# A change to a kernel

A Trainium2 kernel in raw Bass. Each change is traced through the code before it is run; then its result is given, and at the end why.

## The inputs

From the reference program:

~~~python
D_MODEL = 1024
BATCH = 1
SEQ = 512
DEPTH = 2
CTX_LEN = 256
GRID_W = 64
MIX_WIDTH = D_MODEL
GLA_HEADS = 4
GLA_DV = MIX_WIDTH // 2 // GLA_HEADS
GLA_DK = GLA_DV // 2
GLA_RANK = 16
GLA_TAU = 16.0
GLA_CHUNK = 64
GLA_K_W = GLA_HEADS * GLA_DK
GLA_V_W = GLA_HEADS * GLA_DV
FOURIER_GROUPS = 4
FOURIER_WIDTH = MIX_WIDTH // 4
CONV_GROUPS = 4
CONV_WIDTH = MIX_WIDTH - GLA_V_W - FOURIER_WIDTH
CONV_K = 3
FFN_HIDDEN = -(-8 * D_MODEL // (3 * 256)) * 256
RMS_EPS = 1e-6
N_MOD = 6
STATE_COLS = GLA_K_W + GLA_V_W + 2 * GLA_RANK
IN_COLS = STATE_COLS + GLA_K_W + GLA_V_W + FOURIER_WIDTH + 3 * CONV_WIDTH
STATE_SPLITS = [GLA_K_W, GLA_K_W + GLA_V_W, GLA_K_W + GLA_V_W + GLA_RANK]
kernel_name = "hybrid_gla_fourier_conv_dit_block"
_drawn_inputs = setup_inputs
def setup_inputs(seed: int = 0) -> dict:
    key = jax.random.key(seed)
    ks = jax.random.split(key, 24)
    f32 = jnp.float32
    D = D_MODEL
    def nrm(k, shape, scale):
        return jax.random.normal(k, shape, f32) * scale
    def gain(k, shape):
        return 1.0 + 0.05 * jax.random.normal(k, shape, f32)
    return {
        "x": nrm(ks[0], (BATCH, SEQ, D), 1.0),
        "c": nrm(ks[1], (BATCH, D), 1.0),
        "ctx": nrm(ks[2], (BATCH, CTX_LEN, D), 1.0),
        "c_ctx": nrm(ks[3], (D,), 1.0),
        "w_mod": nrm(ks[4], (DEPTH, D, N_MOD * D), 0.5 * D ** -0.5),
        "b_mod": nrm(ks[5], (DEPTH, N_MOD * D), 0.02),
        "g_mix_pre": gain(ks[6], (DEPTH, D)),
        "g_mix_post": gain(ks[7], (DEPTH, D)),
        "g_ffn_pre": gain(ks[8], (DEPTH, D)),
        "g_ffn_post": gain(ks[9], (DEPTH, D)),
        "w_in": nrm(ks[10], (DEPTH, D, IN_COLS), D ** -0.5),
        "w_dec_f": nrm(ks[11], (DEPTH, GLA_RANK, GLA_K_W), GLA_RANK ** -0.5),
        "b_dec_f": nrm(ks[12], (DEPTH, GLA_K_W), 0.1),
        "w_dec_b": nrm(ks[13], (DEPTH, GLA_RANK, GLA_K_W), GLA_RANK ** -0.5),
        "b_dec_b": nrm(ks[14], (DEPTH, GLA_K_W), 0.1),
        "gla_norm_w": gain(ks[15], (DEPTH, GLA_V_W)),
        "conv_w": nrm(ks[16], (DEPTH, CONV_K, CONV_WIDTH), CONV_K ** -0.5),
        "conv_b": nrm(ks[17], (DEPTH, CONV_WIDTH), 0.02),
        "w_out": nrm(ks[18], (DEPTH, MIX_WIDTH, D), MIX_WIDTH ** -0.5),
        "w_ffn_in": nrm(ks[19], (DEPTH, D, 2 * FFN_HIDDEN), D ** -0.5),
        "w_ffn_out": nrm(ks[20], (DEPTH, FFN_HIDDEN, D), FFN_HIDDEN ** -0.5),
    }
def setup_inputs(seed=0):
    import zlib
    import numpy as np
    out = dict(_drawn_inputs(seed))
    spreads = {}
    factors = {'ctx': 2.79,
     'c_ctx': 4.06,
     'g_mix_post': 3.214,
     'g_ffn_post': 3.18,
     'b_dec_f': 4.914,
     'b_dec_b': 4.862,
     'gla_norm_w': 5.357,
     'conv_b': 8.0}
    for name, (base, spread) in spreads.items():
        noise = np.random.default_rng([zlib.crc32(name.encode()), seed]).standard_normal(out[name].shape)
        drawn = base * np.exp(spread * noise) if base else spread * noise
        out[name] = __import__('jax').numpy.asarray(drawn.astype(out[name].dtype))
    for name, factor in factors.items():
        out[name] = (out[name] * factor).astype(out[name].dtype)
    return out
~~~

## The kernel

This version passes the check below. Parts that the changes do not touch are left out, as marked.

~~~python
import itertools
from contextlib import ExitStack
import numpy as np
import concourse.bass as bass
from concourse import mybir
from concourse.alu_op_type import AluOpType as ALU
F32 = mybir.dt.float32
F32R = mybir.dt.float32r
I32 = mybir.dt.int32
ACT = mybir.ActivationFunctionType
P = 128
DEPTH, D, SEQ, CTX = 2, 1024, 512, 256
TOK = SEQ + CTX
KT = D // P
TT_ALL, TT_LAT = TOK // P, SEQ // P
HEADS, DK, DV, RANK, CHUNK = 4, 64, 128, 16, 64
HID = 2816 // P
BLOCKS = (8, 8, 6)
# ... lines 19 to 26 left out
W_IN = ([("lr", 0, C_LR)] + [("k", j, j * P) for j in range(2)] + [("v", j, KW + j * P) for j in range(4)]
        + [("r", j, C_R + j * P) for j in range(4)] + [("q", j, C_Q + j * P) for j in range(2)]
        + [("f", j, C_F + j * P) for j in range(2)] + [("c", j, C_C + j * P) for j in range(2)]
        + [("u", j, C_U + j * P) for j in range(2)] + [("b", j, C_B + j * P) for j in range(2)])
STATE_NAMES = ("lr", "k", "v")
# ... lines 32 to 38 stand in the diff
HALF = TOK // 2
LOW_P, LOW_S = (0, 1, 2, 5, 6), (3, 4)
WHOLE = {0: (1, 1), 1: (1, 2), 6: (2, 2)}
READ_ACT, READ_DVE = (0, 3), (1, 2, 4, 5, 6)
def fast_pairs(b):
    first = sum(BLOCKS[:b])
    return range(max(first, FAST), first + BLOCKS[b])
def normal_pairs(L, b):
    first = sum(BLOCKS[:b])
# ... lines 48 to 50 left out
def build_order():
    modk = lambda L, g, ks: order.extend(("modk", L, g, k) for k in ks)
    order = [("pos", 0)]
# ... lines 54 to 60 left out
    def tail(L, w):
# ... lines 62 to 120 left out
        else:
# ... lines 122 to 139 left out
            if more:
# ... lines 141 to 155 left out
                order.extend(("head", L, w, j, 1) for j in range(4))
            else:
# ... lines 158 to 160 left out
                late(7)
                take(7)
                order.append(("mean", L, w, 1))
                steps("res", 1, (0, 2, 4, 6, 1, 3, 5, 7))
# ... lines 165 to 178 stand in the diff
            if 4 <= x <= 9:
                order.append(("turn", L, t.pop(0)))
            if x >= 8:
                if s:
# ... lines 183 to 190 stand in the diff
            order.append(("dstate", L, d.pop(0)))
        tiles = tiles_of(L)
        for tt in tiles:
            order.append(("four", L, tt))
# ... lines 195 to 198 left out
        for a, tt in enumerate(tiles):
# ... lines 200 to 224 left out
ORDER = build_order()
def chunks_of(e):
    kind, L = e[0], e[1]
# ... lines 228 to 244 left out
def tokens(L, name=None):
# ... lines 246 to 257 left out
FOUR_UNITS = ("N1", "N0", "G0", "G1")
FULL = ("z", "turn", "suffix", "dstate", "four", "gate", "score", "o", "msq", "mean")
class Plan:
    def __init__(self):
        self.n0, self.full, self.before, self.acc = {}, {}, {}, {}
        n, used, kinds, copies, acc = 0, dict.fromkeys(("A0", "A1", "N0", "N1", "G0", "G1"), 0), {}, {}, 0
        g = 0
        for e in ORDER:
            kind, L = e[0], e[1]
            self.n0[e] = n
# ... lines 268 to 274 stand in the diff
                units = [f"A{acc % 2}"]
                self.acc[e] = acc % 2
                acc += 1
            elif kind in ("z", "turn", "four"):
                if kind == "turn":
                    units = ["G0", "G1"]
                elif kind == "four":
                    units = [FOUR_UNITS[tiles_of(L).index(e[2]) % 4]]
                else:
                    units = [f"G{g % 2}"]
                    g += 1
            elif kind == "suffix":
                units = ["N1"]
            elif kind == "dstate":
                units = ["G0", "G1"]
            elif kind == "gate":
                units = [f"G{e[3]}"]
            elif kind == "dft" and e[2] == 0:
                units = ["A0", "A1"]
            elif kind == "score":
                units = ["N0", "N1"]
            elif kind == "o":
                units = [f"A{self.tile_turn(L, e[2])}"]
            elif kind == "wout":
                units = []
# ... lines 300 to 312 left out
            elif kind == "late":
                units = [f"A{e[3] % 2}"]
            elif kind == "mean" or kind == "sq" and e[4] == 0:
                units = ["G0" if kind == "sq" and e[1:4] == (1, 1, 1) else "G1" if kind == "sq" and e[3] == 0 else f"N{e[3]}"]
# ... lines 317 to 322 left out
            if fk:
                kinds[fk] = kinds.get(fk, 0) + 1
                self.full[e] = kinds[fk]
        self.total = n
    @staticmethod
    def tile_turn(L, tt):
        return tiles_of(L).index(tt) % 2
PLAN = Plan()
# ... lines 331 to 336 stand in the diff
IN_PSUM = (("rstd", 0, 0, 0), ("mean", 0, 0, 0), ("mean", 0, 1, 0), ("mean", 1, 0, 0), ("mean", 1, 0, 1), ("mean", 1, 1, 0), ("mean", 1, 1, 1),
           ("rstd", 0, 1, 0), ("rstd", 1, 0, 0), ("rstd", 1, 1, 0))
RSTD = {e: i + 1 for i, e in enumerate(x for x in ORDER if x[0] in ("mean", "rstd"))}
LOWS = {e: i + 1 for own in (True, False)
        for i, e in enumerate(x for x in ORDER if x[0] == "nrm" and (x[4] in LOW_V) == own)}
# ... lines 342 to 353 left out
TWICE = {(0, 1): PLAN.n0[("ffn_out", 0, 2)], (1, 0): PLAN.n0[("wout", 1)], (1, 1): PLAN.n0[("ffn_out", 1, 2)]}
KEPT = {n + RING + j: (L, j) for (L, _), n in TWICE.items() for j in range(4)}
FIRST_FFN = PLAN.n0[("ffn_in", 0, 0, 0)]
def replaced(n):
    return n - 2 * RING if n - RING in KEPT else n - RING
def apart(p):
    return PIECES[p][:3] == ("modk", 1, 2) and 2 <= PIECES[p][3] < 6
def piece_before(p):
    if apart(p):
# ... lines 363 to 374 stand in the diff
        def sem(name):
            return ctx.enter_context(nc.semaphore(name))
        first = ExitStack()
        with first:
# ... lines 379 to 381 left out
        raw = sb("raw", [P, RAW, 1024])
# ... lines 383 to 396 left out
        ident = sb("ident", [P, P])
# ... lines 398 to 406 left out
        mraw = sb("mraw", [P, 2, MW])
        mrow = sb("mrow", [P, 512])
        modT = sb("modT", [P, 48, 2])
# ... lines 410 to 452 left out
        with mix:
# ... lines 454 to 458 left out
            S = sb("S", [P, 2, 12, 2, DV], stack=mix)
            r_s = sb("r_s", [P, 4, TOK], stack=mix)
            early, late = ExitStack(), ExitStack()
            with early:
# ... lines 463 to 467 left out
                bg = sb("bg", [P, 2, TOK], stack=early)
# ... lines 469 to 477 left out
            return ctx.enter_context(nc.psum_tensor(name, [P, n], F32))
        A = [ps("A0", 1024), ps("A1", 1024)]
        N = ps("N", 1024)
        G = [ps("G0", 512), ps("G1", 512)]
# ... lines 482 to 487 stand in the diff
        full = {k: sem(f"full_{k}") for k in FULL}
        one_in, ident_in = sem("one_in"), sem("ident_in")
        par_in, consts_in, x_in, ctx_in, wd_in = (
            sem("par_in"), sem("consts_in"), sem("x_in"), sem("ctx_in"), sem("wd_in"))
        x_kept, x_back, out_sent = sem("x_kept"), sem("x_back"), sem("out_sent")
        eps_set = sem("eps_set")
        csil_zero, csil_ready = sem("csil_zero"), sem("csil_ready")
        lr_ones = sem("lr_ones")
        zneg_ready, zln_ready, ku_ready = sem("zneg_ready"), sem("zln_ready"), sem("ku_ready")
        ab_hi, four_f, four_hi, four_lo = sem("ab_hi"), sem("four_f"), sem("four_hi"), sem("four_lo")
        conv_f, conv_hi, conv_ready = sem("conv_f"), sem("conv_hi"), sem("conv_ready")
        qk_ready, r_scaled = sem("qk_ready"), sem("r_scaled")
        osq_ready, orstd_ready, yg_ready, yhi_ready, ylo_ready = (
            sem("osq_ready"), sem("orstd_ready"), sem("yg_ready"), sem("yhi_ready"), sem("ylo_ready"))
        ssq_ready, rstd_ready, xnew_ready, sq_ready, sq_used = (
            sem("ssq_ready"), sem("rstd_ready"), sem("xnew_ready"), sem("sq_ready"), sem("sq_used"))
        haff_ready, hhi_ready = sem("haff_ready"), sem("hhi_ready")
        yn_ready, rstd_copied, half_done = sem("yn_ready"), sem("rstd_copied"), sem("half_done")
        hlo_ready_p, hlo_ready_v = sem("hlo_ready_p"), sem("hlo_ready_v")
        pair_in, sums_ready, f_hi, f_lo, f_used = (
            [sem(f"pair_in{j}") for j in range(2)], sem("sums_ready"), sem("f_hi"), sem("f_lo"), sem("f_used"))
        f_lo_v, f_got, f_sum, f_step = sem("f_lo_v"), sem("f_got"), sem("f_sum"), sem("f_step")
        f_silu, f_gated = sem("f_silu"), sem("f_gated")
        t_sum, t_hi, t_lo, t1_moved, h_whole = sem("t_sum"), sem("t_hi"), sem("t_lo"), sem("t1_moved"), sem("h_whole")
        coef_step, mrow_ready, mod_turned = sem("coef_step"), sem("mrow_ready"), sem("mod_turned")
        ghi_ready, g_ready = sem("ghi_ready"), sem("g_ready")
        dve_step, act_step = sem("dve_step"), sem("act_step")
        def col(L, at, n=1):
            return par[:, L * PCOLS + at:L * PCOLS + at + n]
# ... lines 517 to 540 left out
        def read_out(eng, e):
            for u, before in PLAN.before[e]:
                eng.wait_ge(free[u], before + 1)
        def proj(L, name, j):
# ... lines 545 to 551 left out
        def sum_bank(e):
            at = PLAN.before[e if e[0] == "mean" else ("sq",) + e[1:4] + (0,)][0][0]
            t0, t1, _ = span(e)
            return {"N0": N[:, 0:t1 - t0], "N1": N[:, 512:512 + t1 - t0], "G0": G[0][:, 0:t1 - t0],
                    "G1": G[1][:, 0:t1 - t0]}[at]
        def rstd_at(e):
            t0, t1, _ = span(e)
# ... lines 559 to 563 left out
        def scaled(e, j):
            t0, t1, _ = span(e)
            return ((N, G[1]) if e[3] else A)[j % 2][:, 0:t1 - t0]
        affine = {k: (N[:, 0:SEQ], A[1][:, 0:SEQ])[i % 2] for i, k in enumerate(LOW_V)}
# ... lines 568 to 575 stand in the diff
            return raw0[:, p - 2, :] if 2 <= p < KT else mraw[:, p % 2, :]
        def piece_in(p):
            if apart(p):
                return apart_in[PIECES[p][3] - 2], 16
            if 2 <= p < KT:
                return first_in[p - 2], 16
            return mod_in[p % 2], 16 * (1 + sum(1 for q in range(p % 2, p, 2) if not apart(q) and not 2 <= q < KT))
# ... lines 583 to 616 left out
        def f_weight(t, q, pos):
            s, cols = ring_half(q, pos)
# ... lines 619 to 643 left out
        part, up = mrow[:, 0:HALF], ssq[:, 0:TOK]
# ... lines 645 to 647 left out
        def _(sp):
            sp.dma_start(par[:, :], cols).then_inc(par_in, 16)
            sp.dma_start(one_d[:, :], wide[:, 256:384]).then_inc(one_in, 16)
            def piece(p):
# ... lines 652 to 657 stand in the diff
            sp.dma_start(posc[:, :, :], pos_col).then_inc(x_in, 16)
            sp.dma_start(x[:, :, 0:SEQ], xT[:, :, 0:SEQ]).then_inc(x_in, 16)
            for p in range(KT):
                if p == X_PIECES:
                    sp.dma_start(x[:, :, SEQ:TOK], xT[:, :, SEQ:TOK]).then_inc(ctx_in, 16)
                    sp.dma_start(ident[:, :], wide[:, 512:640]).then_inc(ident_in, 16)
                piece(p)
            def pair_read(q):
                sp.wait_ge(f_lo, 5 * (q + 1))
                sp.wait_ge(sums_ready, 4 * (q + 1))
            def pair(q):
                if q > 1:
                    pair_read(q - 2)
                if q % 2 == 0:
                    for j in range(2):
                        sp.dma_start(raw[:, j, :], pairs[q, :, j, :]).then_inc(pair_in[0], 16)
                else:
                    if q == 1:
                        sp.wait_ge(mod_used, PIECE[("modk", 1, 0, KT - 1)] + 1)
# ... lines 677 to 687 stand in the diff
                    if n == n_out(b):
                        sp.wait_ge(lo_done, n)
                        for m in fast_pairs(b):
                            if m == fast_pairs(b)[1]:
                                sp.wait_ge(chunk_used, n)
                            pair(m - FAST)
                        pair_read(fast_pairs(b)[-2] - FAST)
                if n == FIRST_FFN + RING + 1:
                    sp.wait_ge(xnew_ready, KT + RES[("res", 0, 0, 1, KT - 1)])
                    for s in range(0, KT, 4):
                        sp.dma_start(x_keep[:, s:s + 4, :], x[:, s:s + 4, :]).then_inc(x_kept, 16)
                if n == RAW:
                    sp.wait_ge(xnew_ready, KT)
                    sp.wait_ge(ctx_in, 16)
                    for k in range(0, KT, 2):
                        sp.dma_start(x_keep[:, k:k + 2, :], x[:, k:k + 2, :]).then_inc(x_kept, 16)
                if n >= RAW:
                    sp.wait_ge(lo_done, n - RAW + 1)
                sp.dma_start(raw[:, n % RAW, 0:WIDTH[n]], stream[n, :, 0:WIDTH[n]]).then_inc(raw_in[n % RAW], 16)
                if n == RING - 1:
                    sp.dma_start(wd[:, :], wdec[:, 0, :]).then_inc(wd_in, 16)
                    for dst, src in ((mask, masks), (mat, mats), (chan, wide[:, 0:256]), (one_v, wide[:, 384:512])):
                        sp.dma_start(dst[:], src).then_inc(consts_in, 16)
        @block.gpsimd
        def _(pool):
            done = [0]
            pool.wait_ge(coef_step, 1)
# ... lines 715 to 733 left out
            for e in ORDER:
# ... lines 735 to 739 left out
                if e[0] == "fold":
                    low_until(PLAN.n0[("wout", e[1])])
                    T = tokens(e[1])
# ... lines 743 to 765 left out
        def _(pe):
            def unit_free(e):
                for u, before in PLAN.before[e]:
                    if before:
                        pe.wait_ge(free[u], before)
            def split_matmul(dst, n, ranges, k, src, first, last):
                (wh, wl), (hi, lo) = k_tile(n, k), src
                for a, b, p in ((wh, hi, 0), (wh, lo, 1), (wl, hi, 2)):
                    for t0, t1, at in ranges:
                        m = pe.matmul(dst[:, at:at + t1 - t0], a, b[:, k, t0:t1], start=(first and p == 0),
                                      stop=(last and p == 2))
                return m
            def project(dst, n, ranges, src, K=KT, ready=None, first=0):
                for i in range(K):
                    k = (first + i) % K
                    if ready:
                        ready(k)
                    m = split_matmul(dst, n, ranges, k, src, i == 0, i == K - 1)
# ... lines 784 to 790 stand in the diff
                pe.wait_ge(*piece_in(p))
                for j in range(4):
                    mm = pe.matmul(dst[32 * j:32 * j + 32, 0:512], csil[:, k, :], piece_at(p)[:, 512 * j:512 * j + 512],
                                   start=(k == 0), stop=(k == KT - 1))
                mm.then_inc(mod_used, 1)
            def own_part(e, s):
                t0, t1, _ = parts(e)[s]
                return [(t0, t1, t0)]
            H = (h_hi, h_lo)
            for e in ORDER:
                kind, L = e[0], e[1]
                n0 = PLAN.n0[e]
                if kind == "modk":
                    modulate(e)
                elif kind == "mturn":
                    if MTURN[e] == 1:
# ... lines 807 to 813 stand in the diff
                    if e[2] < 2:
                        continue
                    unit_free(e)
                    lo_wait(pe, n0)
                    project(A[PLAN.acc[e]], n0, in_banks(tokens(L, name)), H).then_inc(chunk_used, 1)
                elif kind == "head":
                    w, j, s = e[2:]
                    to = ("ffn_in", L, 0, 0) if w == 0 else ("proj", L + 1, j)
# ... lines 822 to 824 left out
                    dst = A[j % 2][:, own] if w == 0 else A[PLAN.acc[to]]
# ... lines 826 to 833 left out
                    m = project(dst, n, own_part(("nrm",) + pre, s), H, ready=lambda k: h_wait(pe, *pre, s, k))
                    if s == len(parts(("nrm",) + pre)) - 1:
                        m.then_inc(chunk_used, 1)
                elif kind == "late":
# ... lines 838 to 841 left out
                    dst = A[e[3] % 2][:, SEQ // 2:] if L else A[e[3] % 2]
                    project(dst, n, own_part(e, 1), src, K=K).then_inc(chunk_used, 1)
# ... lines 844 to 895 left out
                elif kind == "dft":
# ... lines 897 to 906 left out
                    for ch in range(2):
                        for a, tt in enumerate(tts):
                            for part in range(2):
                                at = 512 * part + (HALF_SEQ if ctx_part else 0)
                                dst = A[ch][:, at:at + w]
# ... lines 912 to 993 left out
                elif kind == "fast":
                    moving = [h_block(0, 0), h_block(1, 0), t_block(2), h_block(0, 1), t_block(3), h_block(1, 1), t_block(4)]
                    def product(q, pos):
                        m = in_block(q, pos)
                        u = BANK_UNIT[m % 8]
                        before = divmod(7 * q + pos - 8, 7)
# ... lines 1000 to 1005 left out
                        dst = bank(q, pos)
# ... lines 1007 to 1011 left out
                        for k in range(4):
                            cols = slice(k * P, (k + 1) * P)
# ... lines 1014 to 1048 left out
                elif kind == "mean":
                    unit_free(e)
                    t0, t1, _ = span(e)
# ... lines 1052 to 1058 left out
                elif kind == "sq":
                    s, k = e[3:]
                    t0, t1, _ = span(e)
# ... lines 1062 to 1067 left out
        def _(act):
            steps = [0]
            def link(ins):
                steps[0] += 1
                ins.then_inc(act_step, 1)
                act.wait_ge(act_step, steps[0])
            def high(n, i=None, per=4, width=None):
# ... lines 1075 to 1083 left out
                if n >= RING:
                    before = replaced(n) + 1
# ... lines 1086 to 1119 left out
            def fast_pair(b, q, last):
# ... lines 1121 to 1143 left out
                act.activation(up[:, hi_half], bank(q, 3), ACT.Copy).then_inc(f_got, 1)
# ... lines 1145 to 1151 left out
                act.activation(sil[:, 0:TOK], sil[:, 0:TOK], ACT.Silu).then_inc(f_silu, 1)
# ... lines 1153 to 1165 left out
                act.activation(g_hi[:, gp:gp + 1, :], sqb[:, 0:1, :], ACT.Copy).then_inc(ghi_ready, 1)
            for e in ORDER:
                kind, L = e[0], e[1]
                n0, nc_ = PLAN.n0[e], len(chunks_of(e))
                if kind == "modk":
                    if e[3] == KT - 1:
                        at = MTURN[("mturn", L, e[2])]
# ... lines 1173 to 1179 stand in the diff
                elif kind == "proj":
                    name, j, _ = W_IN[e[2]]
# ... lines 1182 to 1187 stand in the diff
                    src = A[PLAN.acc[e]]
                    act.wait_ge(chunk_used, n0 + 1)
                    if name == "lr":
                        half = lambda t, r: t[64 * r:64 * r + 32, 0:T].rearrange("p (a c t) -> p c a t", c=2, t=P)[:, r, :, :]
                        act.activation(half(lrT, 0), half(src, 0), ACT.Copy)
                        act.activation(half(lrT, 1), half(src, 1), ACT.Copy).then_inc(free[f"A{PLAN.acc[e]}"], 1)
                        high(n0 + RING)
                        act.preload_act_table_set(LN_SET)
                        continue
                    dst = {"k": kT[:, j % 2, 0:T], "v": (vst if j < 2 else cgz)[:, j % 2, 0:T], "q": qT[:, j % 2, 0:T],
                           "f": uF[:, j % 2, 0:T], "c": cgz[:, j % 2, 0:T], "b": bg[:, j % 2, 0:T], "r": r_s[:, j, 0:T]}[name]
                    src = src[:, 0:T]
                    if e[2] > 1:
                        dst, src = by_bank(dst, T), out_banks(PLAN.acc[e], T)
# ... lines 1202 to 1210 left out
                elif kind == "z":
# ... lines 1212 to 1215 left out
                    act.activation(zs[:, b, :], zs[:, b, :], ACT.Ln, bias=1.0).then_inc(zln_ready, 1)
                    if L == 0 and e[2] % 2:
                        high(n0 - 1 + RING)
                elif kind == "turn":
                    j = e[2]
                    act.wait_ge(full["turn"], PLAN.full[e])
                    dst = ktok[:, :, j * P:(j + 1) * P] if j < 2 else vtok[:, :, (j - 2) * P:(j - 1) * P]
                    for half, (a, b) in enumerate(((0, 4), (4, 6))):
                        m = act.activation(dst[:, a:b, :], G[half][:, 0:(b - a) * P].rearrange("p (a b) -> p a b", b=P), ACT.Copy)
                        m.then_inc(free[f"G{half}"], 1)
# ... lines 1226 to 1302 left out
                elif kind == "ffn_in" and L == 0:
                    act.preload_act_table_set("silu_and_others")
                    for q in range(FAST):
# ... lines 1306 to 1314 left out
                        if q == 0:
                            act.wait_ge(hlo_ready_v, LOWS[("nrm", 0, 1, 1, LOW_V[-1])])
                            for k in LOW_V:
                                for t0, t1, v in segments(TOK)[1:]:
                                    act.activation(y[:, k, t0:t1], y[:, k, t0:t1], ACT.Identity,
                                                   bias=coef[:, 0, 3, k, v:v + 1]).then_inc(h_whole, 1)
# ... lines 1321 to 1334 left out
                elif kind == "ffn_in":
                    T, nb = tokens(L), BLOCKS[e[2]]
# ... lines 1337 to 1383 left out
                elif kind == "sq":
                    s, k = e[3:]
                    t0, t1, _ = span(e)
# ... lines 1387 to 1398 left out
                elif kind == "nrm":
                    k, (t0, t1, v) = e[4], span(e)
                    act.wait_ge(haff_ready, NRM[e])
                    dst = h_hi if k in LOW_V else y
# ... lines 1403 to 1407 left out
                    if e[1:4] == (0, 1, 0) and k in LOW_V:
                        act.activation(y[:, k, t0:t1], affine_at(e), ACT.Identity,
                                       bias=coef[:, L, 3, k, v:v + 1]).then_inc(h_whole, 1)
# ... lines 1411 to 1413 left out
                elif kind == "keep":
                    s = e[2]
                    t0, t1, _ = parts(("nrm", L, 0))[s]
                    act.wait_ge(xnew_ready, KT + RES[("res", 0, 1, s, KT - 1)])
                    for k in range(0, KT, 4):
                        act.dma_start(x_keep[:, k:k + 4, t0:t1], x[:, k:k + 4, t0:t1]).then_inc(x_kept, 16)
                elif kind == "send":
                    s = e[1]
                    t0, t1, _ = parts(("res", 1, 1))[s]
# ... lines 1423 to 1428 left out
        def _(dve):
            steps = [0]
            def link(ins):
                steps[0] += 1
                ins.then_inc(dve_step, 1)
                dve.wait_ge(dve_step, steps[0])
            marks = itertools.count()
            def marked(done):
                m = next(marks)
                dve.memset(mark[:, m:m + 1], 0.0).then_inc(done, 1)
            dve.memset(eps[:, :], EPS).then_inc(eps_set, 1)
            dve.memset(csil[:, :, :], 0.0).then_inc(csil_zero, 1)
# ... lines 1441 to 1454 stand in the diff
                            gain = col(L, PG + KT * {1: 0, 2: 1, 4: 2, 5: 3}[w], KT)
                            m = dve.scalar_tensor_tensor(coef[:, L, w, :, v], src[:, :, v], 1.0 if w % 3 == 1 else 0.0,
                                                         gain, ALU.add, ALU.mult)
                m.then_inc(coef_step, 1)
# ... lines 1459 to 1477 left out
            def first_sums(b, step):
                q = fast_pairs(b)[0] - FAST
                dve.wait_ge(chunk_used, n_out(b) - 2 + step)
# ... lines 1481 to 1493 left out
            def fast_pair(b, q, last):
# ... lines 1495 to 1507 left out
                dve.tensor_tensor(part, part, bank(q, 2), ALU.add).then_inc(f_sum, 1)
# ... lines 1509 to 1516 left out
                dve.tensor_tensor(part, part, bank(q, 4), ALU.add).then_inc(f_sum, 1)
# ... lines 1518 to 1524 left out
                dve.tensor_tensor(sil[:, hi_half], sil[:, hi_half], bank(q, 5), ALU.add).then_inc(f_sum, 1)
# ... lines 1526 to 1529 left out
                dve.tensor_tensor(up[:, lo_half], part, bank(q, 6), ALU.add).then_inc(f_sum, 1)
                dve.wait_ge(f_silu, q + 1)
                dve.wait_ge(f_sum, summed(q, 6))
                dve.tensor_tensor(sil[:, 0:TOK], sil[:, 0:TOK], up, ALU.mult).then_inc(f_gated, 1)
# ... lines 1534 to 1536 left out
            for e in ORDER:
                kind, L = e[0], e[1]
                n0 = PLAN.n0[e]
                if kind == "pos":
                    dve.wait_ge(x_in, 48)
                    for k in range(KT):
                        p = posr[:, k, :].rearrange("p (r c) -> p r c", c=1).to_broadcast([P, 8, 64]) if k < 4 else \
                            posc[:, k - 4:k - 3, :].to_broadcast([P, 8, 64])
# ... lines 1545 to 1556 stand in the diff
                    if e[2] == 0:
                        dve.wait_ge(x_kept, X_KEPT[L])
                        dve.memset(lrT[32:33, :], 1.0)
                        dve.memset(lrT[96:97, :], 1.0).then_inc(lr_ones, 1)
                        dve.memset(S[:, 0, 8, :, :], 0.0)
                        link(dve.memset(S[:, 1, 11, :, :], 0.0))
                    if name == "r":
                        read_out(dve, e)
                        dve.tensor_scalar(r_s[:, j, 0:T], r_s[:, j, 0:T], col(L, PGN + j), None, ALU.mult).then_inc(r_scaled, 1)
                    if name == "u":
                        read_out(dve, proj(L, "c", j))
                        dve.wait_ge(chunk_used, n0 + 1)
# ... lines 1569 to 1571 left out
                    if name == "b":
# ... lines 1573 to 1581 left out
                        dve.tensor_tensor(bg[:, j, 0:T], bg[:, j, 0:T], cv[:, 0:T], ALU.mult).then_inc(conv_f, 1)
                elif kind == "z":
# ... lines 1584 to 1590 left out
                    m.then_inc(free[PLAN.before[e][0][0]], 1)
# ... lines 1592 to 1623 left out
                elif kind == "dft":
                    T = tokens(L)
# ... lines 1626 to 1635 left out
                elif kind == "fold":
                    for ch in range(2):
                        u, before = PLAN.before[("dft", L, 0)][ch]
# ... lines 1639 to 1693 left out
                elif kind in ("wout", "ffn_out"):
                    last = kind == "wout" or e[2] == 2
                    add = kind == "ffn_out" and e[2] > 0
                    t0, t1, _ = parts(e)[0] if last else (0, tokens(L), 0)
# ... lines 1698 to 1729 left out
                elif kind == "take":
                    w, m = e[2:]
                    t0, t1, _ = parts(e)[1]
# ... lines 1733 to 1785 left out
                elif kind == "ffn_in":
                    T, nb = tokens(L), BLOCKS[e[2]]
# ... lines 1788 to 1826 left out
                elif kind == "nrm":
# ... lines 1828 to 1844 left out
                    if k == KT - 1 and at in IN_PSUM:
# ... lines 1846 to 1848 left out
                        before = ("mean", L, w - 1, 0) if w else ("mean", L - 1, 1, 0)
                        if before in IN_PSUM:
                            marked(free["N0"])
def stream_layout(a):
# ... lines 1853 to 1858 left out
    def tile(w, k0, K, m):
        return w[k0 * P:(k0 + K) * P, m:m + P].reshape(K, P, -1).transpose(1, 0, 2)
    for e in ORDER:
        for i, c in enumerate(chunks_of(e)):
            dst = out[PLAN.n0[e] + i]
# ... lines 1864 to 1877 left out
def pair_layout(a):
    out = np.zeros((HID - FAST, P, 2, KT, P), np.float32)
    for q, p in enumerate(range(FAST, HID)):
# ... lines 1881 to 1883 left out
    return out.reshape(HID - FAST, P, 2, KT * P)
def mod_layout(a):
    out = np.zeros((len(PIECES), P, 4, 4, P), np.float32)
    for (_, L, g, k), dst in zip(PIECES, out):
# ... lines 1888 to 1893 stand in the diff
    s_, t_ = t[:, None] % CHUNK, t[None, :] % CHUNK
    half = CHUNK // 2
    before, after = same & (s_ <= t_), same & (s_ >= t_)
    mats = [before, before * 1.0 - (same & (s_ < half)), after, after * 1.0 - (same & (s_ >= half)),
            same & (s_ > t_), same & (s_ < t_), np.stack([t < CHUNK, t >= CHUNK], 1)]
    mats = np.concatenate([m.astype(np.float32) for m in mats], 1) / 16.0
    masks = np.stack([before, after], 1).astype(np.int32)
    a = 2 * np.pi * (np.outer(np.arange(64), np.arange(64)) % 64) / 64
# ... lines 1902 to 1906 left out
    wide = np.concatenate([chan, np.full((P, P), 1.0 / D), np.full((P, P), 1.0 / DV), np.eye(P)], 1)
# ... lines 1908 to 1916 left out
def kernel(**inputs):
# ... lines 1918 to 1922 left out
    masks, mats, wide, pos = constants()
    column = lambda v: v.reshape(-1, P).T
    cols = []
    for L in range(DEPTH):
        cols += [column(a[k][L]) for k in ("b_mod", "g_mix_pre", "g_mix_post", "g_ffn_pre", "g_ffn_post", "conv_w",
                                           "conv_b", "gla_norm_w")]
    cols += [column(a["c"][0]), column(a["c_ctx"])]
    wdec = _np.zeros((97, DEPTH, 512), _np.float32)
    for L in range(DEPTH):
        wdec[0:16, L, 0:256], wdec[32, L, 0:256] = a["w_dec_f"][L], a["b_dec_f"][L]
        wdec[16:32, L, 256:512], wdec[32, L, 256:512] = a["w_dec_b"][L], a["b_dec_b"][L]
    wdec[64:97] = wdec[0:33]
    arrays = {
# ... lines 1936 to 1941 stand in the diff
        "cols": _np.concatenate(cols, 1),
        "wdec": wdec,
        "masks": masks,
        "mats": mats,
        "wide": wide,
    }
    arrays = {k: _np.ascontiguousarray(v) for k, v in arrays.items()}
    nc = _bacc.Bacc("TRN2", target_bir_lowering=False, num_devices=1, dynamic_dma_scratch_size=1024)
    args = [nc.dram_tensor(k, v.shape, _mybir.dt.from_np(v.dtype), kind="ExternalInput").ap() for k, v in arrays.items()]
    args.append(nc.dram_tensor("x_keep", (P, KT, TOK), F32, kind="Internal").ap())
# ... lines 1952 to 1956 left out
~~~

## The check

Each version is built for the chip and then run in the instruction-level simulator with its race detector on. The run must end, and the outputs must be finite and agree with the reference within bounds. A version can fail by a data race, a semaphore race, a deadlock, NaN or inf, wrong values, a read of memory that it has not written, or a refusal by the build. The simulator fills memory that was never written with NaN and refuses most reads of bytes that still belong to an earlier tile.

## Change 1, to the kernel above

~~~diff
--- before.py
+++ after.py
@@ -32,7 +32,9 @@
 RAW, RING = 2, 4
 STEPS = [(0, 4), (1, 5), (0, 5), (1, 4), (0, 0), (1, 3), (0, 1), (1, 2), (0, 2), (1, 1), (0, 3), (1, 0)]
 GROUPS, MW = 3, 2048
-MOD_UNIT = {(0, 0): "G0", (0, 1): "N0", (0, 2): "N0", (1, 0): "G0", (1, 1): "N0", (1, 2): "G0"}
+DOTS = {0: dict([(x, 3) for x in range(4, 8)] + [(x, 2) for x in range(8, 18)]),
+        1: dict([(x, 2) for x in range(4, 8)] + [(x, 1) for x in range(8, 16)])}
+DOT_GROUPS = {0: (1, 2), 1: (1,)}
 X_PIECES = 2
 PB, PG, PCW, PCB, PGN, PCOLS = 0, 48, 80, 86, 88, 92
 FAST = 4
@@ -165,14 +167,9 @@
                 order.append(("send", 1))
     for L in range(DEPTH):
         z, t, s, d = list(range(TT_ALL)), list(range(6)), list(range(12)), list(range(12))
+        m = [16 * g + i for g in DOT_GROUPS[L] for i in range(16)]
         for x, (name, j, _) in enumerate(W_IN):
             order.append(("proj", L, x))
-            if 3 <= x < 3 + KT:
-                modk(L, 1, (x - 3,))
-            if x == 3 + KT:
-                order.append(("mturn", L, 1))
-            if L == 0 and 4 + KT <= x < 4 + 2 * KT:
-                modk(L, 2, (x - 4 - KT,))
             if 1 <= x <= 3:
                 order.append(("z", L, z.pop(0)))
                 order.append(("z", L, z.pop(0)))
@@ -183,8 +180,10 @@
                     order.append(("suffix", L, s.pop(0)))
                 if x >= 9 and d:
                     order.append(("dstate", L, d.pop(0)))
-        if L == 0:
-            order.append(("mturn", 0, 2))
+            for _ in range(DOTS[L].get(x, 0)):
+                order.append(("dot", L, m.pop(0)))
+            if x == max(DOTS[L]):
+                order.extend(("mcoef", L, g) for g in DOT_GROUPS[L])
         while d:
             if s:
                 order.append(("suffix", L, s.pop(0)))
@@ -268,7 +267,7 @@
             n += len(chunks_of(e))
             units = []
             if kind == "modk" and e[3] == 0:
-                units = [MOD_UNIT[e[1:3]]]
+                units = ["G0"]
             elif kind == "proj":
                 if e[2] == 0:
                     acc = 0
@@ -331,6 +330,10 @@
 PIECES = [e for e in ORDER if e[0] == "modk"]
 PIECE = {e: i for i, e in enumerate(PIECES)}
 MTURN = {e: i + 1 for i, e in enumerate(x for x in ORDER if x[0] == "mturn")}
+COEF = {e: i + 1 for i, e in enumerate(x for x in ORDER if x[0] in ("mturn", "mcoef"))}
+TILES = [e for e in ORDER if e[0] == "dot"]
+TILE = {e: i for i, e in enumerate(TILES)}
+L0_TILES = sum(DOTS[0].values())
 LOW_V = (0, 3, 5, 7)
 SQ, NRM, RES = ({e: i + 1 for i, e in enumerate(x for x in ORDER if x[0] == kind)} for kind in ("sq", "nrm", "res"))
 YN = {e: i + 1 for i, e in enumerate(x for x in ORDER if x[:4] == ("res", 1, 1, 1) and x[4] % 2)}
@@ -363,12 +366,19 @@
         return PLAN.n0[("wout", 1)] + KT
     if PIECES[p][:3] == ("modk", 1, 2) and PIECES[p][3] >= 6:
         return PLAN.n0[("wout", 1)] + KT
-    if PIECES[p][1:3] == (1, 1) and PIECES[p][3] < 2:
-        return PLAN.n0[("proj", 1, 0)] + RING
+    if PIECES[p][1:3] == (1, 0) and PIECES[p][3] < 2:
+        return PLAN.n0[("proj", 0, 19)] + RAW + RING - 1
+    if PIECES[p][1:3] == (1, 2) and PIECES[p][3] < 2:
+        return PLAN.n0[("proj", 1, 17)] + RAW + RING - 1
     if PIECES[p][1:] == (1, 0, 7):
         return PLAN.n0[("late", 0, 0, 0)] + 11
     return PLAN.n0[PIECES[p - 2]] + RAW + RING - 1
-def bass_hybrid_block(nc: bass.Bass, stream, pairs, modw, xT, pos_row, pos_col, cols, wdec, masks, mats, wide, x_keep, out):
+def tile_before(t):
+    L = TILES[t][1]
+    if t - (L0_TILES if L else 0) < 2:
+        return PLAN.n0[("proj", 1, 0)] + RING if L else PLAN.n0[("proj", 0, 1)] + RAW + RING - 1
+    return PLAN.n0[TILES[t - 2]] + RAW + RING - 1
+def bass_hybrid_block(nc: bass.Bass, stream, pairs, modw, modv, vecs, xT, pos_row, pos_col, cols, wdec, masks, mats, wide, x_keep, out):
     with ExitStack() as ctx:
         def sb(name, shape, dt=F32, stack=None):
             return (stack or ctx).enter_context(nc.sbuf_tensor(name, shape, dt))
@@ -482,6 +492,8 @@
         first_in = [sem(f"first_in{j}") for j in range(KT - 2)]
         apart_in = [sem(f"apart_in{j}") for j in range(4)]
         mod_in, mod_used = [sem(f"mod_in{j}") for j in range(2)], sem("mod_used")
+        vec_in, vec_silu = sem("vec_in"), sem("vec_silu")
+        tile_in, tile_used = [sem(f"tile_in{j}") for j in range(2)], sem("tile_used")
         raw_in = [sem(f"raw_in{j}") for j in range(RAW)]
         hi_done, lo_done, chunk_used = sem("hi_done"), sem("lo_done"), sem("chunk_used")
         free = {u: sem(f"free_{u}") for u in ("A0", "A1", "N0", "N1", "G0", "G1")}
@@ -568,8 +580,10 @@
         def affine_at(e):
             t0, t1, _ = span(e)
             return affine[e[4]][:, 0:t1 - t0] if ("rstd",) + e[1:4] in IN_PSUM and e[4] in LOW_V else y[:, e[4], t0:t1]
-        def mod_bank(L, g):
-            return G[0] if MOD_UNIT[L, g] == "G0" else N
+        def tile_at(t):
+            return mraw[:, 0, 1024 * (t % 2):1024 * (t % 2) + 1024]
+        def vec_at(v):
+            return mraw[:, 1, 1024 * v:1024 * v + 1024]
         def piece_at(p):
             if apart(p):
                 return piece_apart[PIECES[p][3] - 2]
@@ -652,6 +666,7 @@
                 if apart(p):
                     sp.wait_ge(ylo_ready, 6 + len(tiles_of(1)))
                 elif p >= KT:
+                    sp.wait_ge(tile_used, L0_TILES if PIECES[p][2] == 0 else len(TILES))
                     sp.wait_ge(mod_used, max(q for q in range(p) if q % 2 == p % 2 and not apart(q) and not 2 <= q < KT) + 1)
                 sp.dma_start(piece_at(p), modw[p]).then_inc(piece_in(p)[0], 16)
             sp.dma_start(posr[:, :, :], pos_row).then_inc(x_in, 16)
@@ -677,11 +692,22 @@
                     sp.dma_start(m_flat[:, 2 * H4:2 * H4 + 1024], pairs[q, :, 0, :]).then_inc(pair_in[1], 16)
                     for j in (1, 2):
                         sp.dma_start(A_raw(q, 2, j), pairs[q, :, 1, 512 * (j - 1):512 * j]).then_inc(pair_in[1], 16)
-            p = KT
+            def tile(t):
+                if t in (0, L0_TILES):
+                    if t:
+                        sp.wait_ge(chunk_used, TWICE[0, 1] + KT)
+                    sp.wait_ge(mod_used, PIECE[("modk", 1 if t else 0, 0, KT - 1)] + 1)
+                    nv = 1 if t else 2
+                    sp.dma_start(mraw[:, 1, 0:1024 * nv], vecs[:, 0:1024 * nv].to_broadcast([P, 1024 * nv])).then_inc(vec_in, 16)
+                if t > 1:
+                    sp.wait_ge(tile_used, t - 1)
+                sp.dma_start(tile_at(t), modv[t]).then_inc(tile_in[t % 2], 16)
+            p, t = KT, 0
             for n in range(N_CHUNKS):
+                while t < len(TILES) and tile_before(t) <= n:
+                    tile(t)
+                    t += 1
                 while p < len(PIECES) and piece_before(p) <= n:
-                    if PIECES[p] == ("modk", 1, 1, 0):
-                        sp.wait_ge(chunk_used, TWICE[0, 1] + KT)
                     piece(p)
                     p += 1
                 for b in range(len(BLOCKS)):
@@ -784,7 +810,7 @@
                 return m
             def modulate(e):
                 _, L, g, k = e
-                p, dst = PIECE[e], mod_bank(L, g)
+                p, dst = PIECE[e], G[0]
                 unit_free(e)
                 if p == 0:
                     pe.wait_ge(csil_ready, 1)
@@ -807,7 +833,7 @@
                         pe.wait_ge(ident_in, 16)
                     pe.wait_ge(mrow_ready, MTURN[e])
                     for b in range(4):
-                        mm = pe.transpose(mod_bank(L, e[2])[:, b * P:(b + 1) * P], mrow[:, b * P:(b + 1) * P], ident[:, :])
+                        mm = pe.transpose(G[0][:, b * P:(b + 1) * P], mrow[:, b * P:(b + 1) * P], ident[:, :])
                     mm.then_inc(mod_turned, 1)
                 elif kind == "proj":
                     name, j, _ = W_IN[e[2]]
@@ -1173,7 +1199,7 @@
                         act.wait_ge(mod_used, PIECE[e] + 1)
                         if at > 1:
                             act.wait_ge(mod_turned, at - 1)
-                        act.activation(mrow[:, :], mod_bank(L, e[2])[:, 0:512], ACT.Copy).then_inc(mrow_ready, 1)
+                        act.activation(mrow[:, :], G[0][:, 0:512], ACT.Copy).then_inc(mrow_ready, 1)
                 elif e == ("mturn", 0, 0):
                     for j in range(RAW):
                         high(j)
@@ -1182,6 +1208,12 @@
                     T = tokens(L, name)
                     if e[2] == 0:
                         act.wait_ge(x_kept, X_KEPT[L])
+                    if e[2] == min(DOTS[L]):
+                        vec = mraw[:, 1, 0:1024 if L else 2048]
+                        act.wait_ge(vec_in, 16 * (L + 1))
+                        act.activation(vec, vec, ACT.Silu).then_inc(vec_silu, 1)
+                    if L == 0 and (name, j) == ("b", 0):
+                        act.wait_ge(tile_used, L0_TILES)
                     if name == "u":
                         high(n0 + RING)
                         continue
@@ -1441,14 +1473,14 @@
             dve.memset(coef[:, 0, 0, 0, :], 0.0).then_inc(g_ready, 1)
             def gather(L, g):
                 a, b = 16 * g, 16 * g + 16
-                src = mod_bank(L, g)[:, 0:512].rearrange("p (m r) -> p m r", r=32)
+                src = G[0][:, 0:512].rearrange("p (m r) -> p m r", r=32)
                 for v in range(2):
                     m = dve.tensor_tensor(modT[:, a:b, v], src[:, :, v], col(L, PB + a, b - a), ALU.add)
                 return m
             def coefficients(L, a, b):
                 for w in range(a // KT, b // KT):
                     src = modT[:, w * KT:(w + 1) * KT, :]
-                    for v in range(2):
+                    for v in range(1 if L and w > 1 else 2):
                         if w % 3 == 0:
                             m = dve.tensor_copy(coef[:, L, w, :, v], src[:, :, v])
                         else:
@@ -1545,12 +1577,33 @@
                         xk = x[:, k, 0:SEQ].rearrange("p (r c) -> p r c", r=8)
                         dve.tensor_tensor(xk, xk, p, ALU.add).then_inc(xnew_ready, 1)
                 elif kind == "mturn":
-                    g, unit = e[2], MOD_UNIT[e[1:]]
+                    g = e[2]
                     dve.wait_ge(mod_turned, MTURN[e])
-                    gather(L, g).then_inc(free[unit], 1)
-                    dve.wait_ge(free[unit], PLAN.before[("modk", L, g, 0)][0][1] + 1)
+                    gather(L, g).then_inc(free["G0"], 1)
+                    dve.wait_ge(free["G0"], PLAN.before[("modk", L, g, 0)][0][1] + 1)
                     coefficients(L, 16 * g, 16 * g + 16)
-                    dve.wait_ge(coef_step, MTURN[e])
+                    dve.wait_ge(coef_step, COEF[e])
+                elif kind == "dot":
+                    t, m = TILE[e], e[2]
+                    if t in (0, L0_TILES):
+                        dve.wait_ge(vec_silu, L + 1)
+                    dve.wait_ge(tile_in[t % 2], 16 * (t // 2 + 1))
+                    if L == 0:
+                        if t:
+                            dve.wait_ge(tile_used, t)
+                        unused = bg[:, :, :].rearrange("p a b -> p (a b)")[:, 0:1024]
+                        dve.scalar_tensor_tensor(unused, tile_at(t), 1.0, vec_at(0), ALU.mult, ALU.mult,
+                                                 accum_out=modT[:, m, 0:1])
+                    dve.scalar_tensor_tensor(tile_at(t), tile_at(t), 1.0, vec_at(1 - L), ALU.mult, ALU.mult,
+                                             accum_out=modT[:, m, 1 - L:2 - L]).then_inc(tile_used, 1)
+                elif kind == "mcoef":
+                    a, b = 16 * e[2], 16 * e[2] + 16
+                    dve.wait_ge(tile_used, TILE[("dot", L, b - 1)] + 1)
+                    for v in range(2 - L):
+                        bias = dve.tensor_tensor(modT[:, a:b, v], modT[:, a:b, v], col(L, PB + a, b - a), ALU.add)
+                    link(bias)
+                    coefficients(L, a, b)
+                    dve.wait_ge(coef_step, COEF[e])
                 elif kind == "proj":
                     name, j, _ = W_IN[e[2]]
                     T = tokens(L, name)
@@ -1888,6 +1941,8 @@
         w = a["w_mod"][L][k * P:(k + 1) * P, MW * g:MW * (g + 1)].reshape(P, 4, 4, P)
         dst[...] = w.transpose(0, 2, 1, 3)
     return out.reshape(len(PIECES), P, MW)
+def dot_layout(a):
+    return np.stack([a["w_mod"][L][:, m * P:(m + 1) * P].T for _, L, m in TILES])
 def constants():
     t = np.arange(P)
     same = (t[:, None] // CHUNK) == (t[None, :] // CHUNK)
@@ -1936,6 +1991,8 @@
         "stream": stream_layout(a),
         "pairs": pair_layout(a),
         "modw": mod_layout(a),
+        "modv": dot_layout(a),
+        "vecs": _np.concatenate([a["c"][0], a["c_ctx"]])[None],
         "xT": _np.concatenate([feature_major(a["x"][0]), feature_major(a["ctx"][0])], 2),
         "pos_row": feature_major(pos[::64, 0:D // 2]),
         "pos_col": feature_major(pos[0:64, D // 2:]),
~~~

### Trace

1. The diff, in order.
   - `MOD_UNIT` goes; `DOTS` and `DOT_GROUPS` arrive.
   - `build_order` drops modk (0,1), (0,2), (1,1) and adds `dot` and `mcoef`.
   - Plan puts every remaining modk group in G0.
   - New tables are `COEF`, `TILES`, `TILE` and `L0_TILES`; `piece_before` is revised and `tile_before` is new.
   - Semaphores `vec_in`, `vec_silu`, `tile_in[2]`, `tile_used` are added.
   - `tile_at` and `vec_at` cut `mraw`.
   - SP gains `tile(t)` and a `tile_used` wait in `piece`.
   - PE and ACT use `G[0]`; ACT gains a Silu and a wait before bg.
   - DVE gains `dot` and `mcoef`, and coefficients skips v=1 for L=1, w>1.
   - The host adds `modv` and `vecs`.

2. Counts. `DOTS[0]`: x=4..7 give 12 and x=8..17 give 20, so 32 = 2 groups × 16. `DOTS[1]`: 8 + 8 = 16 = one group. The list `m` is neither overdrawn nor left over. `L0_TILES`=32 and len(TILES)=48. `mcoef` comes at x=17 and x=15, after the last dot of each layer.

3. Does the arithmetic match the mod columns? `modv[t]` is `w_mod[L][:, m*P:(m+1)*P].T`, shape [128,1024], partition = output feature. `vecs` is c then c_ctx. For L=0, `vec_at(0)` feeds `modT[:, m, 0:1]` and `vec_at(1-0)` feeds column 1. For L=1, `vec_at(0)` feeds `modT[:, m, 0:1]`. The bias `col(L, PB + a, b - a)` is the one gather used. The operands match, given that `accum_out` sums the products; the Trainium skill does not say which reduction this form uses, so that remains a risk.

4. Is L=1, v=1 missed? Group 1 covers w=2,3 and group 2 covers w=4,5; both skip v=1. Group 0 of layer 1 (w=0,1) keeps both. Layer 1 sends only latent results: the context is needed only for its state projections, which use w=0,1. Some span lines are left out, but what is printed does not ask for the skipped values.

5. `mraw` occupancy. Pieces 0 and 1 fill slots 0 and 1; pieces 2..7 sit in raw0. `tile(0)` waits `mod_used` ≥ 8, so those bytes are consumed. Tiles take slot 0 in halves [0,1024) and [1024,2048); vectors take slot 1, 2048 columns. Piece 8 = (1,0,0) waits `tile_used` ≥ 32, after every vector and tile read. Piece 16 = (1,2,0) waits for 48. Tile 32 waits `mod_used` for (1,0,7) and `chunk_used` ≥ `TWICE[0, 1] + KT`, the wait that used to guard (1,1,0). The odd pairs in `m_flat` are hence over. All handovers have a wait.

6. DMA semaphore arithmetic. Tile t waits `tile_used` ≥ t-1, meaning dots 0..t-2 are complete, so the reused half is free. Dot t waits `tile_in[t % 2]` ≥ 16*(t//2+1): t=0 gives 16, t=2 gives 32, t=47 gives 384. Tile t+2 is never in flight with tile t, so the skill page's mixed-completion hazard (DMA: why a DMA increments by 16) does not arise. `vec_in` is 16 then 32, and the second DMA is issued after the first was consumed. For pieces, p=8 waits 32 on `mod_in[0]` and p=22 waits 16*7, with prior parity pieces 0,8,10,12,14,16.

7. Is the vector ready? ACT waits `vec_in` 16*(L+1) at x=4, does Silu in place and increments `vec_silu`; dots 0 and 32 wait L+1. The L=1 vector DMA follows `tile_used` 32 through the (1,0) pieces and their `mod_used`. Producer precedes reader.

8. The scratch `unused` in bg: `[P, 2, TOK]` holds 1536 elements, and 1024 are used. Does it share bytes with posr, posc or raw0? Dot 0 follows DVE's wait for `x_kept` at proj 0, whose DMAs SP issues only after `xnew_ready` ≥ KT, so the `pos` reads are finished; and `tile_in` follows `mod_used` ≥ 8 on SP, so raw0 readers are finished. The real bg writer is ACT at ("b",0), x=19, which waits `tile_used` ≥ 32. Successive scratch writes are separated by the `tile_used` ≥ t wait. L=1 does not use the scratch.

9. Within one dot for L=0, the second op overwrites `tile_at(t)` after the first reads it. The skill's VectorE page describes a start-to-start gap that is no visibility fence for read-after-write; here the relation is write-after-read in a strict FIFO engine, both streaming the same pattern, so the later write likely trails the earlier read, though no wait orders the two. The second op does not read the first's outputs. `mcoef` waits `tile_used` for `b - 1`, then `link(bias)`, then coefficients, then `COEF`; read-after-write is covered.

10. Deadlock, first trips. Take layer 0 as one chunk per proj. Tiles 0,1 go at n=6, where SP needs only lo_done ≥ 4. ACT stops at proj 4 for `vec_in`, which is already issued. Tiles 2,3,4 are released at n=10; chunk 9 needed lo_done ≥ 8, which needs chunk 3 used and ACT at proj 3. That does not need DVE past x=4. Tile 4 waits for dot 2, loaded just before it. Tile 5 goes at n=11, needing chunk 4 used; DVE meets it at x=5.

11. Middle and last trips. Tile 14 (x=9) goes at n=14 and waits dot 12 at x=8. Tiles 30,31 go at n=22; the chunk before them needs lo_done ≥ 20, so chunk 15 used and ACT at proj 15, while DVE waits at x=17. In layer 1, tile 47 goes at base+19 and needs chunk 12 used, DVE at x=15. Pieces (1,2,0..1) go at base+22 and wait for 48, with tile 47 already issued. Pieces (1,0,0..1) go at n=24 and wait for 32. No cycle shows.

12. Counters across engines. `MTURN` now numbers (0,0)=1, (1,0)=2, (1,2)=3 and feeds `mrow_ready` and `mod_turned`, raised only for mturn. `coef_step` is raised by each coefficients call, six in all, as `COEF` counts. Pool waits coef_step ≥ 1, unaffected. The remaining groups were in G0 already, so `free["G0"]` matches Plan; N0 loses its modk uses and its frees together.

13. Legality: all new DVE operands are SBUF, fp32, partition 0. The vector DMA repeats its source only, which is allowed, and there are 128 partitions outermost. No SBUF is added.

14. Weighing: the riskiest new access is `unused` in bg, closed by ACT's `tile_used` ≥ `L0_TILES` wait; next is slot 1 of `mraw`, closed by `piece`'s wait. The residual risk is `accum_out` semantics and left-out lines. The forecast is a clean run with agreeing values.

Verdict before the run: it passes the check (chance of passing: 82 in 100).

### Result

The version passed the check.

## Why change 1 passed

A near version failed with a data race:

~~~text
RaceCondition: Single-core race (core 0)
WRITE(bg) without proper synchronization with prior op WRITE(bg) which is DVE instruction #65, but this WRITE is only synchronized with DVE instructions through #63.
Prior Instruction I-11959 : DVE TensorScalarPtr wait:S[tile_in0]>=16 out=[dt.float32@bg_set:[[1536, 128], [1, 1024]], dt.float32@modT_set+32:[[96, 128], [1, 1]]] in=[dt.float32@mraw_set:[[4096, 128], [1, 1024]], 1, dt.float32@mraw_set+2048:[[4096, 128], [1, 1024]]] op0=AluOpType.mult reverse0=False op1=AluOpType.mult reverse1=False apply_transpose=False is_tensor_scalar_addr=False is_scalar_tensor_tensor=True is_tensor_tensor_scan=False negate_second_output=False 
[cut]
~~~

From that version to this one:

~~~diff
--- before.py
+++ after.py
@@ -1590,4 +1590,6 @@
                     dve.wait_ge(tile_in[t % 2], 16 * (t // 2 + 1))
                     if L == 0:
+                        if t:
+                            dve.wait_ge(tile_used, t)
                         unused = bg[:, :, :].rearrange("p a b -> p (a b)")[:, 0:1024]
                         dve.scalar_tensor_tensor(unused, tile_at(t), 1.0, vec_at(0), ALU.mult, ALU.mult,
~~~

The place where this change breaks most easily is the scratch `unused`, a view of `bg[:, :, :]`. Every layer-0 dot writes the same 1024 columns and nobody reads them. The checker still wants an order between two such writes.

Before its first product, each layer-0 dot t after dot 0 runs `dve.wait_ge(tile_used, t)`. The count t is reached when dot t-1's second product has completed, and the checker accepts that for the first product queued ahead of it.

The near version lacks exactly `if t:` and that wait. Its message names a WRITE(bg) after DVE instruction #65, synchronized only through #63. The prior is I-11959, waiting `S[tile_in0]>=16` with output to `bg` and `modT` offset 32, which is dot 0. The later write is dot 1's. `tile_in` cannot cover it, since tile 1 loads without waiting for any dot, while tile 2 and later ones load only after dot 0 has completed.

The rule, from the message, is that DVE program order alone does not order two writes to the same bytes.

The other owners are closed by waits too: ACT waits `tile_used` ≥ `L0_TILES` before the first b projection fills `bg`; `piece` waits 32 or 48 before reusing `mraw`; SP waits `tile_used` ≥ t-1 before refilling a half. How the chip treats overlapping discarded writes is not run.

The trace in hindsight. The forecast was right. Step 8 decided it: it quoted the `tile_used` ≥ t wait between scratch writes, the one line by which the near version differs, though step 14 ranked the ACT handover of `bg` as riskiest instead. The pass settles in the simulator the doubt of step 3 over `accum_out` summing, and that of step 4 over the skipped v=1. Step 4 rested on left-out span lines; steps 10 and 11 assumed one chunk per projection, as `chunks_of` is left out. Step 9 took the write after read inside a dot from strict FIFO; the simulator accepted it, the chip is not run.

To carry over. When a loop on one DVE queue sends unwanted elementwise results to a fixed scratch, check that each write waits on a semaphore raised by the completion of the previous one or of a later DVE compute instruction (not by a trailing nop), or follows an explicit drain, even if nobody reads the scratch and the input waits look sufficient.
